# A change to a kernel

A Trainium2 kernel in raw Bass. Each change is traced through the code before it is run; then its result is given, and at the end why.

## The inputs

From the reference program:

~~~python
D_MODEL = 1024
BATCH = 1
SEQ = 1024
DEPTH = 1
DEC_BATCH = 8
DEC_SEQ = 8
PAST_LEN = 4096
PAGE_SIZE = 128
MLA_HEADS = 8
NOPE_DIM = 64
ROPE_DIM = 32
V_DIM = 64
Q_LORA = 384
KV_LORA = 256
MLA_WIDTH = MLA_HEADS * V_DIM
MLA_SCALE = (NOPE_DIM + ROPE_DIM) ** -0.5
ROPE_THETA = 10000.0
Q_BLOCK = 128
CONV_DIM = D_MODEL // 2
CONV_WIDTH = 3
MEM_LEN = 256
X_HEADS = 4
X_HEAD_DIM = 128
X_WIDTH = X_HEADS * X_HEAD_DIM
X_SCALE = X_HEAD_DIM ** -0.5
N_BRANCH = 3
NORM_EPS = 1e-6
DEEPNORM_ALPHA = (2 * DEPTH) ** 0.25
DEEPNORM_BETA = (8 * DEPTH) ** -0.25
NEG_INF = -1e30
SPLIT_SIZES = (Q_LORA, KV_LORA, ROPE_DIM, MLA_WIDTH,
               CONV_DIM, CONV_DIM, CONV_DIM, CONV_DIM,
               X_WIDTH, X_WIDTH, N_BRANCH * D_MODEL)
IN_COLS = int(sum(SPLIT_SIZES))
SPLIT_POINTS = tuple(int(v) for v in np.cumsum(SPLIT_SIZES)[:-1])
kernel_name = "hybrid_mla_shortconv_memxattn_step"
~~~

The reference program's inputs, by name, type and shape:

~~~text
x_prompt: float32 [1, 1024, 1024]
x_sample: float32 [8, 8, 1024]
mem_prompt: float32 [1, 256, 1024]
cache_ckv: float32 [1, 320, 128, 256]
cache_kr: float32 [1, 320, 128, 32]
cache_conv: float32 [1, 8, 2, 512]
cache_mem_k: float32 [1, 8, 256, 4, 128]
cache_mem_v: float32 [1, 8, 256, 4, 128]
page_table: int32 [8, 32]
w_in: float32 [1, 1024, 7328]
q_norm_g: float32 [1, 384]
kv_norm_g: float32 [1, 256]
w_uq: float32 [1, 384, 768]
w_uk: float32 [1, 256, 8, 64]
w_uv: float32 [1, 256, 8, 64]
conv_w: float32 [1, 3, 512]
w_mk: float32 [1, 1024, 512]
w_mv: float32 [1, 1024, 512]
w_p_mla: float32 [1, 512, 1024]
w_p_conv: float32 [1, 512, 1024]
w_p_x: float32 [1, 512, 1024]
w_o: float32 [1, 1024, 1024]
ln_g: float32 [1, 1024]
ln_b: float32 [1, 1024]
~~~

## The kernel

This version passes the check below. Parts that the changes do not touch are left out, as marked.

~~~python
from contextlib import ExitStack
import numpy as np
import concourse.bass as bass
from concourse import mybir
F32 = mybir.dt.float32
F32R = mybir.dt.float32r
I32 = mybir.dt.int32
ALU = mybir.AluOpType
ACT = mybir.ActivationFunctionType
AX = mybir.AxisListType.X
P = 128
BANK = 512
TOP = 229344
D = 1024
KT = D // P
# ... lines 16 to 20 left out
NT = NPT + 1
# ... lines 22 to 24 left out
QK = NOPE + ROPE
HALF = ROPE // 2
QL, KVL = 384, 256
QT, CT = QL // P, KVL // P
MLAW, CONVD, XH, XD = H * VD, D // 2, 4, 128
# ... lines 30 to 35 left out
NEG = -1e30
C_ZM = LAT
C_B = C_ZM + MLAW
C_C = C_B + CONVD
C_H = C_C + CONVD
C_ZC = C_H + CONVD
C_QX = C_ZC + CONVD
C_ZX = C_QX + XW
C_G = C_ZX + XW
KV_EARLY, KV_MID, DEC_SPACE = 2, 3, 61088
PIECES = [(0, 384), (384, 352), (736, 352)]
NP = len(PIECES)
PW = T // 4
KH = KT // 2
B11, T1, T3, T4, T2, B21, B22 = range(7)
GW = PW // 2
def rows(i):
    return P if i < NPT else NS
def f32(ap):
    return ap.bitcast(F32)
class Map:
    def __init__(self, nc, at):
        self.nc, self.at = nc, at
    def __call__(self, name, shape, dt=F32):
        n = 4
        for s in shape[1:]:
            n *= s
        t = self.nc.alloc_sbuf_tensor_at(name, shape, dt, offset=self.at)
        self.at += (n + 31) // 32 * 32
        return t
def project_latents(nc, ps, a, k, at):
    m = Map(nc, k["low"])
    xs, junk = m("p1_xs", [P, 2, D]), m("p1_junk", [P, QL])
    W = LAT + XW
    m = Map(nc, k["high"])
    RAW, CUT = 7, 256
    wr = m("p1_wr", [P, RAW, LAT])
    NW = 2 * KT
    def width(u):
        return LAT if u < KT else XW
    m = Map(nc, k["top"])
    k["uq"], k["ukv"] = m("p2_uq", [P, QT, H * QK]), m("p2_kv", [P, 2, CT, H * VD])
    k["uq_in"] = k["sem"]("p2_uq_in")
    m = Map(nc, at)
    xh, xl = m("p1_xh", [P, KT, T], F32R), m("p1_xl", [P, KT, T], F32R)
    w_at = m.at
    whl, wll = m("p1_whl", [P, KT, LAT], F32R), m("p1_wll", [P, KT, LAT], F32R)
    whq, wlq = m("p1_whq", [P, KT, XW], F32R), m("p1_wlq", [P, KT, XW], F32R)
    k["w_end"] = m.at
    def halves(u):
        return (whl, wll, u) if u < KT else (whq, wlq, u - KT)
    assert w_at + 4 * (2 * QT * H * QK + 4 * CT * H * VD) <= w_at + 8 * KT * LAT
    m = Map(nc, w_at)
    k["uqh"], k["uql"] = m("p2_uqh", [P, QT, H * QK], F32R), m("p2_uql", [P, QT, H * QK], F32R)
    k["kvh"], k["kvl"] = m("p2_kvh", [P, 2, CT, H * VD], F32R), m("p2_kvl", [P, 2, CT, H * VD], F32R)
    k["qkv_at"] = m.at
    uqh, uql, kvh, kvl = k["uqh"], k["uql"], k["kvh"], k["kvl"]
    m = Map(nc, k["low"])
    gq, gkv = m("p2_gq", [P, QT]), m("p2_gkv", [P, KVL])
    ms, rt = m("p2_ms", [P, NT, 2]), m("p2_rt", [P, NT, 2])
    rstd = m("p2_rstd", [P, NT, 2])
    krt, krs = m("p2_krt", [P, NT, ROPE]), m("p2_krs", [P, NT, ROPE])
    k["kr"] = m("p2_kr", [P, NT, ROPE])
    k["qkv_low"] = m.at
    tok, kr = k["tok"], k["kr"]
    SETS = 8
    size = 4 * 4 * GW
    places = [at - (4 - z) * size for z in range(4)] + [k["qkv_at"] + z * size for z in range(3)] + [k["w_end"]]
    t_raw = [Map(nc, where)(f"p1_t_raw{z}", [P, 4, GW]) for z, where in enumerate(places)]
    assert k["qkv_at"] + 3 * size <= w_at + 8 * KT * LAT and k["w_end"] + size <= k["top"] - 4 * 3 * P
    NGR = 4 * KH
    def t_set(n):
        return (n % 4, n // 4) if n < NGR // 2 else (4 + n % 4, (n - NGR // 2) // 4)
    def t_place(n):
        return (n % (NGR // 2)) // 2, n // (NGR // 2), slice(n % 2 * GW, (n % 2 + 1) * GW)
    w_in = a["w_in"][0]
    with ExitStack() as c:
        sem = lambda n: k["sem"]("p1_" + n)
        x_stored = sem("x_stored")
        got, mean, root, rs, normed = sem("got"), sem("mean"), sem("root"), sem("rs"), sem("normed")
        kr_step, uq_step, w_split, kv_split, kv_low = (sem("kr_step"), sem("uq_step"), sem("w_split"), sem("kv_split"),
# ... lines 117 to 122 stand in the diff
        wh_done, wl_done = sem("wh_done"), sem("wl_done")
        lat_done, squared, kept = sem("lat_done"), sem("squared"), sem("kept")
        qx_done, qx_kept, zeroed = sem("qx_done"), sem("qx_kept"), sem("zeroed")
        t_step = sem("t_step")
        t_out = [sem(f"t_out{z}") for z in range(SETS)]
        block = c.enter_context(nc.Block())
        @block.sync
        def _(sp):
            sp.dma_start(k["ident"][:, :], a["ident"]).then_inc(consts, 16)
            def w_dma(u):
                if u >= RAW:
                    sp.wait_ge(wl_done, u - RAW + 1)
                    if u - RAW < KT:
                        sp.wait_ge(wl2_done, u - RAW + 1)
                src = w_in[u % KT * P:(u % KT + 1) * P]
                src = src[:, 0:LAT] if u < KT else src[:, C_QX:C_QX + XW]
                sp.dma_start(wr[:, u % RAW, 0:width(u)], src).then_inc(w_got[u % RAW], 16)
            def t_store(n):
                z, _ = t_set(n)
                kt, pp, cols = t_place(n)
                cols = slice(pp * PW + cols.start, pp * PW + cols.stop)
                sp.wait_ge(t_step, 4 * (n + 1))
                sp.dma_start(k["t_kept"][:, :, kt, cols].rearrange("b p w -> p b w"), t_raw[z][:, :, :]
                             ).then_inc(t_out[z], 16)
            def b_store(n):
                blk, part, pp = n // 4, n // 2 % 2, n % 2
                kh, th = ((0, 0), (1, 0), (1, 1))[blk]
                tiles = -((2 * pp + th + 1) * -PW // P)
                sp.wait_ge((xh_done, xl_done)[part], tiles)
                src = (xh, xl)[part][:, kh * KH:(kh + 1) * KH, (2 * pp + th) * PW:(2 * pp + th + 1) * PW]
                sp.dma_start(k["x_kept"][(B11, B21, B22)[blk]][part][:, :, pp * PW:(pp + 1) * PW], f32(src)
                             ).then_inc(x_stored, 16)
            def x_dma(i):
# ... lines 156 to 167 stand in the diff
                if i < 6:
                    w_dma(KT + 2 * i - 4)
                    w_dma(KT + 2 * i - 3)
                if 5 <= i < 8:
                    b_store(4 * (i - 5))
                    b_store(4 * (i - 5) + 2)
            sp.dma_start(k["uq"][:, :, :], a["w_uq"][0].rearrange("(t p) n -> p t n", p=P)).then_inc(k["uq_in"], 16)
            sp.dma_start(k["ukv"][:, 0], a["w_uk"][0].rearrange("(t p) h n -> p t (h n)", p=P)).then_inc(k["uq_in"], 16)
            sp.dma_start(k["ukv"][:, 1], a["w_uv"][0].rearrange("(t p) h n -> p t (h n)", p=P)).then_inc(k["uq_in"], 16)
            for n in range(4):
                t_store(n)
            sp.wait_ge(turned, NT)
            sp.dma_start(gq[:, :], a["q_norm_g"][0].rearrange("(t p) -> p t", p=P),
                         allow_slow_non_contiguous=True).then_inc(got, 16)
            sp.dma_start(gkv[:, :], a["kv_norm_g"].broadcast_to([P, KVL])).then_inc(got, 16)
            sp.wait_ge(wl_done, NW)
            sp.dma_start(k["cos"][:, :, :], a["cos"]).then_inc(got, 16)
            sp.dma_start(k["sin"][:, :, :], a["sin"]).then_inc(got, 16)
            sp.dma_start(k["causal"][:, :], a["causal"]).then_inc(got, 16)
            for n in range(4, NGR // 2):
                t_store(n)
            for n in range(1, 12, 2):
                b_store(n)
                if n >= 5:
                    t_store((NGR + n - 5) // 2)
            for n in range(NGR // 2 + 4, NGR):
                t_store(n)
            sp.wait_ge(x_stored, 16 * 12)
            for z in range(4, SETS):
                sp.wait_ge(t_out[z], 32)
        @block.tensor
        def _(pe):
# ... lines 200 to 221 stand in the diff
                    for n, (x, w) in enumerate(((xh, whl), (xh, wll), (xl, whl))):
# ... lines 223 to 233 stand in the diff
            pe.wait_ge(xl_done, NT)
            pe.wait_ge(wh_done, NW)
            pe.wait_ge(wl_done, NW)
            for h in range(XH):
                for n, (t0, tn) in enumerate(PIECES):
                    g = h * NP + n
                    if g >= 4:
                        pe.wait_ge(qx_kept, g - 3)
                    wc = slice(h * P, (h + 1) * P)
                    for t in range(KT):
                        for j, (w, x) in enumerate(((whq, xh), (whq, xl), (wlq, xh))):
                            last = pe.matmul(ps[:, g % 4, 0:tn], w[:, t, wc], x[:, t, t0:t0 + tn],
                                             start=(t == 0 and j == 0), stop=(t == KT - 1 and j == 2))
                    last.then_inc(qx_done, 1)
        @block.scalar
        def _(act):
            def x_hi(i):
                r = rows(i)
                act.wait_ge(turned, i + 1)
                src = ps[:, 2 * (i % 2):2 * (i % 2) + 2, :].rearrange("p b (j w) -> p (b j) w", w=P)
                nc.scalar.activation(xh[:, :, i * P:i * P + r], src[:, :, 0:r], ACT.Copy).then_inc(xh_done, 1)
            def w_hi(u):
                hi, _, t = halves(u)
                act.wait_ge(w_got[u % RAW], 16 * (u // RAW + 1))
                nc.scalar.activation(hi[:, t, :], wr[:, u % RAW, 0:width(u)], ACT.Copy).then_inc(wh_done, 1)
            def squares(i):
                r = rows(i)
                act.wait_ge(kept, i + 1)
                if i:
                    act.wait_ge(squared, 2 * i)
                nc.scalar.activation(junk[0:r, :], k["tok"][0:r, i, 0:QL], ACT.Square,
                                     accum_out=k["ssq"][0:r, i, 0:1]).then_inc(squared, 1)
                act.wait_ge(squared, 2 * i + 1)
# ... lines 267 to 280 stand in the diff
                    w_hi(KT + 2 * i + 1)
                squares(i)
            act.wait_ge(mean, 1)
            nc.scalar.activation(rt[:, :, :], ms[:, :, :], ACT.Sqrt).then_inc(root, 1)
            act.wait_ge(lat_done, NT)
            act.wait_ge(k["uq_in"], 48)
            for j in range(2):
                nc.scalar.activation(kvh[:, j], k["ukv"][:, j], ACT.Copy).then_inc(kv_split, 1)
            for h in range(XH):
                for n, (t0, tn) in enumerate(PIECES):
                    g = h * NP + n
                    act.wait_ge(qx_done, g + 1)
                    if h == 1 and n == 0:
                        for z in range(4):
                            act.wait_ge(t_out[z], 32)
                    pn = min(tn, SEQ - t0)
                    last = nc.scalar.activation(k["qx"][:, h, t0:t0 + pn], ps[:, g % 4, 0:pn], ACT.Copy, scale=X_SCALE)
                    if pn < tn:
                        last = nc.scalar.activation(k["qx_s"][:, h, :], ps[:, g % 4, pn:tn], ACT.Copy, scale=X_SCALE)
                    last.then_inc(qx_kept, 1)
        @block.vector
        def _(dve):
            dve.memset(k["ssq"][NS:P, NT - 1, :], 1.0).then_inc(zeroed, 2)
            def w_lo(t):
                dve.wait_ge(wh_done, t + 1)
                dve.tensor_tensor(wll[:, t, CUT:LAT], wr[:, t % RAW, CUT:LAT], f32(whl[:, t, CUT:LAT]), ALU.subtract
                                  ).then_inc(wl2_done, 1)
            def x_lo(i):
                r = rows(i)
                dve.wait_ge(xh_done, i + 1)
                src = ps[:, 2 * (i % 2):2 * (i % 2) + 2, :].rearrange("p b (j w) -> p (b j) w", w=P)
                tok = slice(i * P, i * P + r)
                dve.tensor_tensor(xl[:, :, tok], src[:, :, 0:r], f32(xh[:, :, tok]), ALU.subtract).then_inc(xl_done, 1)
            def make(n):
                z, again = t_set(n)
                kt, pp, cols = t_place(n)
                dve.wait_ge(xl_done, NT if pp else 5)
                if again:
                    dve.wait_ge(t_out[z], 16 * again)
                elif n < 4:
                    dve.wait_ge(wl_done, NW)
                by_block = lambda x: f32(x[:, :, :]).rearrange("p (k t) (z h w) -> p t k z h w", k=2, z=2, h=2)[
                    :, kt, :, pp, :, cols]
                f = t_raw[z]
                dve.tensor_tensor(f[:, :, :].rearrange("p (k h) w -> p k h w", k=2), by_block(xh), by_block(xl), ALU.add
                                  ).then_inc(t_step, 1)
                dve.wait_ge(t_step, 4 * n + 1)
                dve.tensor_tensor(f[:, 0:2, :], f[:, 1:4:2, :], f[:, 0:2, :], ALU.subtract).then_inc(t_step, 1)
                dve.wait_ge(t_step, 4 * n + 2)
                dve.tensor_tensor(f[:, 3, :], f[:, 3, :], f[:, 0, :], ALU.subtract).then_inc(t_step, 1)
# ... lines 331 to 347 stand in the diff
                        make(n)
            dve.wait_ge(squared, 2 * NT)
            for j, n in ((0, QL), (1, KVL)):
                last = dve.tensor_scalar(ms[:, :, j:j + 1], k["ssq"][:, :, j:j + 1], 1.0 / n, EPS, ALU.mult, ALU.add)
            last.then_inc(mean, 1)
            dve.wait_ge(root, 1)
            dve.reciprocal(rstd[:, :, :], rt[:, :, :]).then_inc(rs, 1)
            dve.wait_ge(rs, 1)
            dve.wait_ge(got, 80)
            for i in range(NT):
                r = rows(i)
                dve.tensor_scalar(tok[0:r, i, 0:QL], tok[0:r, i, 0:QL], rstd[0:r, i, 0:1], None, ALU.mult)
                dve.scalar_tensor_tensor(out=tok[0:r, i, QL:QL + KVL], in0=tok[0:r, i, QL:QL + KVL],
                                         scalar=rstd[0:r, i, 1:2], in1=gkv[0:r, :], op0=ALU.mult,
                                         op1=ALU.mult).then_inc(normed, 1)
                if i % 2 and i >= 3:
                    make(NGR // 2 + i // 2 - 1)
            uq = k["uq"]
            dve.wait_ge(k["uq_in"], 48)
            for t in range(QT):
                dve.tensor_scalar(uq[:, t, :], uq[:, t, :], gq[:, t:t + 1], None, ALU.mult).then_inc(uq_step, 1)
            make(NGR // 2 + 3)
            for t in range(QT):
                dve.wait_ge(uq_step, t + 1)
                dve.tensor_copy(uqh[:, t, :], uq[:, t, :]).then_inc(w_split, 1)
            make(NGR // 2 + 4)
            for t in range(QT):
                dve.wait_ge(w_split, t + 1)
                dve.tensor_tensor(uql[:, t, :], uq[:, t, :], f32(uqh[:, t, :]), ALU.subtract)
            make(NGR // 2 + 5)
            raw = tok[:, :, QL + KVL:LAT]
            for tt, r in ((slice(0, NPT), P), (slice(NPT, NT), NS)):
                dve.tensor_tensor(krt[0:r, tt], raw[0:r, tt], k["cos"][0:r, tt], ALU.mult)
                dve.tensor_tensor(krs[0:r, tt, 0:HALF], raw[0:r, tt, HALF:ROPE], k["sin"][0:r, tt, 0:HALF], ALU.mult)
                dve.tensor_tensor(krs[0:r, tt, HALF:ROPE], raw[0:r, tt, 0:HALF], k["sin"][0:r, tt, HALF:ROPE],
                                  ALU.mult).then_inc(kr_step, 1)
            dve.wait_ge(kr_step, 2)
            dve.tensor_tensor(kr[:, 0:NPT], krt[:, 0:NPT], krs[:, 0:NPT], ALU.add)
            dve.tensor_tensor(kr[0:NS, NPT], krt[0:NS, NPT], krs[0:NS, NPT], ALU.add)
            make(NGR // 2 + 6)
            dve.wait_ge(normed, NT)
            dve.tensor_copy(k["cn"][:, :], tok[0:NS, NPT, QL:QL + KVL])
            make(NGR // 2 + 7)
        @block.gpsimd
        def _(pool):
            for u in range(NW):
                hi, lo, t = halves(u)
                pool.wait_ge(wh_done, u + 1)
                mine = slice(0, CUT if u < KT else XW)
                nc.gpsimd.tensor_tensor(lo[:, t, mine], wr[:, u % RAW, mine], f32(hi[:, t, mine]), ALU.subtract
                                        ).then_inc(wl_done, 1)
            pool.wait_ge(lat_done, NT)
            for j in range(2):
                pool.wait_ge(kv_split, j + 1)
                nc.gpsimd.tensor_tensor(kvl[:, j], k["ukv"][:, j], f32(kvh[:, j]), ALU.subtract).then_inc(kv_low, 1)
HEAD_PARTS = (2, 0, 3, 1)
def make_qkv(nc, ps, a, k, at):
    uqh, uql, kvh, kvl, kr, tok = k["uqh"], k["uql"], k["kvh"], k["kvl"], k["kr"], k["tok"]
    assert at <= k["qkv_at"] - 4 * (2 * QT * H * QK + 4 * CT * H * VD)
    ch = Map(nc, at)("p2_ch", [P, 2, QT, P], F32R)
    m = Map(nc, k["qkv_low"])
    t1, t2 = m("p2_t1", [P, H, ROPE]), m("p2_t2", [P, H, ROPE])
    cl = m("p2_cl", [P, 2, QT, P], F32R)
    assert m.at <= k["high"]
    gh, gl = k["gh"], Map(nc, k["qkv_at"])("p2_gl", [P, CT, SEQ], F32R)
    kT = k["kT"]
    m = Map(nc, k["qkv_at"] + 2 * 4 * 2 * (QT + CT) * P)
    qh, ql = m("p3_qh", [QK, 2, SEQ], F32R), m("p3_ql", [QK, 2, SEQ], F32R)
    kh, kl = m("p3_kh", [QK, 2, SEQ], F32R), m("p3_kl", [QK, 2, SEQ], F32R)
    k["split"] = qh, ql, kh, kl
    k["split_at"] = k["qkv_at"] + 2 * 4 * 2 * (QT + CT) * P
    assert m.at <= k["top"] - 4 * 3 * P
    order = [NPT] + list(range(NPT))
    LAST = NPT
    with ExitStack() as c:
        sem = lambda n: k["sem"]("p2_" + n)
        out = k["stored"][0]
        turned, ch_done, cl_done = sem("turned"), sem("ch_done"), sem("cl_done")
        q_done, k_done, v_done = sem("q_done"), sem("k_done"), sem("v_done")
        q_kept, k_kept, v_kept = sem("q_kept"), sem("k_kept"), sem("v_kept")
# ... lines 428 to 431 left out
        def head_ends(n):
            part = HEAD_PARTS[n]
            cols = slice((part % 2) * BANK, (part % 2 + 1) * BANK)
            bank = (2, 3, 0, 1)[n]
            if part < 2:
                return ps[0:QK, bank, :], [qh[:, 0, cols]], [ql[:, 0, cols]]
            return (ps[0:ROPE, bank, :], [kh[NOPE:QK, s, cols] for s in range(2)],
                    [kl[NOPE:QK, s, cols] for s in range(2)])
        def key_ends(u):
            cols = slice(u // 4 * BANK, (u // 4 + 1) * BANK)
            return kT[:, u % 4, cols], kh[0:NOPE, 0, cols], kl[0:NOPE, 0, cols]
# ... lines 443 to 452 left out
        def _(pe):
            def turn(p):
                i = order[p]
                r, s = rows(i), p % 2
                if p >= 2:
                    pe.wait_ge(ch_done, p - 1)
                    pe.wait_ge(cl_done, p - 1)
                for t in range(QT + CT):
                    at_ = (2 * s, t * P) if t < QT else (2 * s + 1, (t - QT) * P)
                    last = pe.transpose(ps[:, at_[0], at_[1]:at_[1] + r], tok[0:r, i, t * P:(t + 1) * P],
                                        k["ident"][0:r, 0:r])
                if i == NPT:
                    last = pe.transpose(ps[0:ROPE, 2 * s + 1, CT * P:CT * P + r], kr[0:r, i, :], k["ident"][0:r, 0:r])
                last.then_inc(turned, 1)
            def queries(p):
                r, s = rows(order[p]), p % 2
# ... lines 469 to 472 left out
                for half in range(2):
                    cols = slice(half * 4 * QK, (half + 1) * 4 * QK)
                    for t in range(QT):
                        for n, (x, w) in enumerate(((ch, uqh), (ch, uql), (cl, uqh))):
                            last = pe.matmul(ps[0:r, 4 + half, 0:4 * QK], x[:, s, t, 0:r], w[:, t, cols],
                                             start=(t == 0 and n == 0), stop=(t == QT - 1 and n == 2))
                last.then_inc(q_done, 1)
            def values(p):
                if p > 1:
                    pe.wait_ge(v_kept, p - 1)
                tokens = slice((p - 1) * P, p * P)
# ... lines 484 to 488 left out
            def keys(u):
# ... lines 490 to 493 left out
                tokens = slice(u // 4 * BANK, (u // 4 + 1) * BANK)
                pair = slice(u % 4 * P, (u % 4 + 1) * P)
# ... lines 496 to 509 left out
            turn(0)
            for p in range(LAST):
                turn(p + 1)
# ... lines 513 to 529 left out
        def _(act):
            def hi(p):
                i = order[p]
                r, s = rows(i), p % 2
# ... lines 534 to 545 left out
            def keep_q(p):
                i = order[p]
                r = rows(i)
                act.wait_ge(q_done, p + 1)
                for half in range(2):
                    cols = slice(half * 4 * QK, (half + 1) * 4 * QK)
                    last = nc.scalar.activation(k["q"][:, i, cols] if i < NPT else k["q_s"][:, cols],
# ... lines 553 to 590 left out
        def _(dve):
            def lo(p):
                r, s = rows(order[p]), p % 2
# ... lines 594 to 599 left out
                if p:
                    tokens = slice((p - 1) * P, p * P)
                    last = dve.tensor_tensor(gl[:, :, tokens], c1, f32(gh[:, :, tokens]), ALU.subtract)
                last.then_inc(cl_done, 1)
            def rope(p):
                i = order[p]
                r = rows(i)
# ... lines 607 to 640 left out
def prompt_attention(nc, ps, a, k, at):
    m = Map(nc, k["y_at"])
    k["w_mk"] = m("p4_w_mk", [P, KT, XW])
    k["mem"] = Map(nc, k["top"])("p4_mem", [P, MEM // P, D])
# ... lines 645 to 658 left out
    def turns(g):
        h = g // 4 + 1
        return [("turn", h, part) for part in ((1,), (2, 3), (0,), ())[g % 4]] if g < NB and h < H else []
# ... lines 662 to 666 left out
    def chunks(g):
# ... lines 668 to 670 left out
    for g in range(NB + LAG):
        ring += chunks(g - LAG)[:2] + by_pe(g) + chunks(g - LAG)[2:]
# ... lines 673 to 681 left out
    with ExitStack() as c:
        sem = lambda n: k["sem"]("p3_" + n)
# ... lines 684 to 690 left out
        def wait_out(eng, item):
            if item[0] == "turn":
# ... lines 693 to 695 left out
        def turn_ends(item):
            _, n, part = item
            cols = slice((part % 2) * BANK, (part % 2 + 1) * BANK)
            if part < 2:
                return ps[0:QK, 4 + place[item] % 2, :], qh[:, n % 2, cols], ql[:, n % 2, cols]
            raw = k["kT"][n % 2 * NOPE:(n % 2 + 1) * NOPE, n // 2, cols]
            return raw, kh[0:NOPE, n % 2, cols], kl[0:NOPE, n % 2, cols]
# ... lines 703 to 712 left out
        def _(pe):
            def turn(item):
                _, n, part = item
                p = place[item]
                if p >= 2:
                    wait_out(pe, ring[p - 2])
                for j in range(4):
                    i = (part % 2) * 4 + j
                    src = k["q"][:, i, n * QK:(n + 1) * QK]
                    last = pe.transpose(ps[0:QK, 4 + p % 2, j * P:(j + 1) * P], src, k["ident"][:, :])
                last.then_inc(turned, 1)
# ... lines 724 to 733 left out
            def scores(n):
# ... lines 735 to 742 left out
                q = slice(i * P, (i + 1) * P)
# ... lines 744 to 763 left out
            for g in range(NB + LAG):
                if g < NB:
                    scores(2 * g)
                if not pairs(g - LAG):
                    scores(2 * g + 1)
                    for item in by_pe(g):
                        turn(item)
                for x, pair in enumerate(pairs(g - LAG)):
# ... lines 772 to 775 left out
                    if x == 0:
                        for item in by_pe(g):
                            turn(item)
# ... lines 779 to 784 left out
        def _(act):
# ... lines 786 to 814 left out
            for g in range(NB + LAG + 1):
                mine = [item for item in chunks(g - LAG) if chunk_no[item] % 2 == 0]
# ... lines 817 to 829 left out
        def _(dve):
# ... lines 831 to 864 left out
            for g in range(NB + LAG + 1):
                mine = [item for item in chunks(g - LAG) if chunk_no[item] % 2 == 1]
# ... lines 867 to 891 left out
S, LAG, AHEAD, NSC, IN_FLIGHT = 4, G, 6, G + 4, 4
ROWK, NH, NAT, RAWR = 8, NG // 2, 10, 4
RPP = PAGE // ROWK
def decode_space(nc, k, at):
# ... lines 896 to 899 left out
    e["rows"] = m("p5_rows", [P, NH], I32)
# ... lines 901 to 920 left out
def turn_key_group(dve, e, n):
    h, part = n // 2, slice(n % 2 * 4, n % 2 * 4 + 4)
# ... lines 923 to 933 left out
def gather_pages(nc, a, e, h):
# ... lines 935 to 938 left out
    nc.gpsimd.indirect_dma_start(e["raw_c"][:, raw_slot(h), :, :].rearrange("p a c -> p (a c)"), None, rows_in,
                                 bass.IndirectOffsetOnAxis(e["rows"][:, h:h + 1], 0),
                                 bounds_check=RPP * a["cache_ckv"].shape[1] - 1).then_inc(e["raw_in"][raw_slot(h)], 16)
def gather_rotary(nc, a, e, h):
    rows_in = a["cache_kr"].rearrange("o n (p a) c -> (o n p) (a c)", a=ROWK)
    nc.gpsimd.indirect_dma_start(e["raw_r"][:, h % RAWR, :], None, rows_in,
                                 bass.IndirectOffsetOnAxis(e["rows"][:, h:h + 1], 0),
                                 bounds_check=RPP * a["cache_kr"].shape[1] - 1).then_inc(e["raw_r_in"][h % RAWR], 16)
def cross_prompt(nc, ps, a, k, at, e, clear_old):
# ... lines 948 to 967 left out
    with ExitStack() as c:
        sem = lambda n: k["sem"]("p4_" + n)
# ... lines 970 to 972 left out
        lat_done, lat_kept = sem("lat_done"), sem("lat_kept")
# ... lines 974 to 982 left out
        def _(sp):
            sp.dma_start(e["row_in"][:, :], a["row_in"]).then_inc(pages_in, 16)
            sp.dma_start(w[1][:, :, :], a["w_mv"][0].rearrange("(t p) n -> p t n", p=P)).then_inc(w_got, 16)
            for j in range(ROWK):
                src = a["page_table"].rearrange("b (q j) -> j (b q)", j=ROWK)[j:j + 1, :].broadcast_to([RPP, NH])
                sp.dma_start(e["rows"][RPP * j:RPP * (j + 1), :], src, allow_slow_non_contiguous=True).then_inc(pages_in, 16)
# ... lines 989 to 1003 left out
        def _(pe):
# ... lines 1005 to 1010 left out
            def memory(kind, low, chunks):
                for t in chunks:
# ... lines 1013 to 1041 left out
            last.then_inc(lat_done, 1)
# ... lines 1043 to 1131 left out
        def _(dve):
            by_seq = lambda x: x.rearrange("p b (h w) -> p h b w", w=DECS)
            def mem_low(z):
                dve.wait_ge(mh_done, z + 1)
                cols = slice(2 * z, 2 * z + 2)
                dve.tensor_tensor(memTl[:, cols, :], ps[:, z, :].rearrange("p (t w) -> p t w", w=MEM),
                                  f32(memTh[:, cols, :]), ALU.subtract).then_inc(ml_done, 1)
# ... lines 1139 to 1162 left out
            dve.tensor_scalar(e["rows"][:, :], e["rows"][:, :], float(RPP), e["row_in"][:, :], ALU.mult, ALU.add
                              ).then_inc(rows_done, 1)
            dve.wait_ge(lat_done, 1)
# ... lines 1166 to 1213 left out
def load_x(sp, k, late, blk, part):
    sp.dma_start(f32(late["x"][blk][part][:, :, :]), k["x_kept"][blk][part]).then_inc(late["x_in"][blk], 16)
def split_high(nc, act, e, n):
    blk = T_ORDER[n]
    hi, lo = e["x"][blk]
    act.wait_ge(e["x_in"][blk], e["x_all"][blk])
# ... lines 1220 to 1224 left out
def late_space(nc, k, e, at, dec_at):
# ... lines 1226 to 1238 left out
    x_in = [k["sem"](f"p7_x_in{z}") for z in range(3)]
    late["x_in"] = {blk: x_in[z] for z, part in enumerate(X_PARTS) for blk in part}
    late["x_all"] = {blk: 16 * sum(1 if b in T_ORDER else 2 for b in part) for part in X_PARTS for blk in part}
# ... lines 1242 to 1251 left out
def decode_attention(nc, ps, a, k, at, e, late, clear_old):
    R = H * DECS
# ... lines 1254 to 1267 left out
    on, pair_id = m("p5_on", [P, KVL]), m("p5_pair_id", [P, R])
# ... lines 1269 to 1277 left out
    with ExitStack() as c:
        sem = lambda n: k["sem"]("p5_" + n)
# ... lines 1280 to 1310 left out
        def _(pe):
# ... lines 1312 to 1325 left out
            def scores(n, part):
                b, new = n // G, n % G == G - S
                x = key_slot(n)
                cols = lambda i, f: ps[f * R:(f + 1) * R, bank_at(n) + i, 0:S * 64].rearrange("p (x w a) -> p x a w", x=S, a=2)
# ... lines 1330 to 1336 left out
                for d in part:
                    for f in range(2):
                        for i in range(4):
                            rows = slice(32 * i, 32 * (i + 1))
                            last = pe.matmul(cols(i, f), q_rows[rows, b % 2, d, :],
                                             kT[rows, x:x + S, 2 * f:2 * f + 2, d, :], start=(d == 0), stop=False,
# ... lines 1343 to 1345 left out
                for f in range(2):
                    for i in range(4):
                        rows = slice(32 * i, 32 * (i + 1))
                        last = pe.matmul(cols(i, f), qrope[rows, b, :], rT[rows, x:x + S, 2 * f:2 * f + 2, :],
# ... lines 1350 to 1601 left out
def merge_groups():
# ... lines 1603 to 1607 left out
    for br in BRANCHES:
        groups += [("gate", br, d, C_G + br * D + d * P) for d in range(0, KT, 2)]
# ... lines 1610 to 1617 left out
def merge_space(nc, k, at, late):
# ... lines 1619 to 1638 left out
    e["s_done"], e["w_hi"], e["w_lo"] = k["sem"]("p7_s_done"), k["sem"]("p7_w_hi"), k["sem"]("p7_w_lo")
# ... lines 1640 to 1672 left out
def w_high(nc, act, e, q):
    wait_source(act, e, q)
    nc.scalar.activation(e["w"][:, q % NW, 0], w_source(e, q), ACT.Copy).then_inc(e["w_hi"], 1)
def w_low(nc, pool, e, q):
    pool.wait_ge(e["w_hi"], q + 1)
    nc.gpsimd.tensor_tensor(e["w"][:, q % NW, 1], w_source(e, q), f32(e["w"][:, q % NW, 0]), ALU.subtract
                            ).then_inc(e["w_lo"], 1)
def w_sum(dve, e, g, i):
    n = 2 * g
    first, second = e["sums"]
    if i == S1:
        wait_raw(dve, e, n + 1)
        wait_raw(dve, e, n)
        if g:
            dve.wait_ge(e["w_lo"], NPROD * (g - 1) + S3 + 1)
        op = dve.tensor_tensor(first[:, :, :], raw_half(e, n, 1), raw_half(e, n + 1, 1), ALU.add)
    elif i == S2:
        if g:
            dve.wait_ge(e["w_lo"], NPROD * (g - 1) + S4 + 1)
        dve.wait_ge(e["s_done"], 4 * g + 1)
        op = dve.tensor_tensor(second[:, :, :], first[:, :, :], raw_half(e, n, 0), ALU.subtract)
    elif i == S3:
        dve.wait_ge(e["w_lo"], NPROD * g + S1 + 1)
        dve.wait_ge(e["s_done"], 4 * g + 2)
        op = dve.tensor_tensor(first[:, :, :], raw_half(e, n, 0), raw_half(e, n, 1), ALU.subtract)
    else:
        dve.wait_ge(e["w_lo"], NPROD * g + S2 + 1)
        op = dve.tensor_tensor(second[:, :, :], raw_half(e, n + 1, 0), second[:, :, :], ALU.subtract)
    op.then_inc(e["s_done"], 1)
def wait_raw_free(sp, e, n):
# ... lines 1703 to 1705 left out
    if old < RU1:
        g = old // 2
        sp.wait_ge(e["s_done"], 4 * g + 3 + old % 2)
        sp.wait_ge(e["w_lo"], NPROD * g + (A22 if old % 2 else A11) + 1)
    else:
        sp.wait_ge(e["w_lo"], NQ1 + 2 * (old - RU1) + 2)
def cross_decode(nc, ps, a, k, at, e):
# ... lines 1713 to 1718 left out
    R = P // XH
# ... lines 1720 to 1733 left out
    with ExitStack() as c:
        sem = lambda n: k["sem"]("p6_" + n)
# ... lines 1736 to 1763 left out
        def _(pe):
            def turn(b):
                pe.wait_ge(kv_in[b], 32)
                if b >= 2:
                    pe.wait_ge(kt_low, b - 1)
                    pe.wait_ge(kt_high, b - 1)
                for h in range(XH):
                    for j in range(MT):
                        last = pe.transpose(ps[:, 2 * (b % 2) + h // 2, (h % 2) * MEM + j * P:(h % 2) * MEM + (j + 1) * P],
                                            kv(b)[:, 0, j, h * P:(h + 1) * P], k["ident"][:, :])
                last.then_inc(k_turned, 1)
# ... lines 1775 to 1814 left out
            for r in range(DECB + 4):
                in_step(((r, turn), (r - 1, scores), (r - 2, turn_probs), (r - 3, values), (r - 4, turn_out)))
# ... lines 1817 to 1892 left out
def merge(nc, ps, a, k, e):
# ... lines 1894 to 1909 left out
    raw_o = slabs("p8_raw_o", ring_at[:2], [P, D])
# ... lines 1911 to 1915 left out
    oh = slabs("p8_oh", [block_at(B21, 0) + 4 * D * t for t in range(6)] + [block_at(T3, 1) + 4 * D * t for t in range(2)],
               [P, D], F32R)
    ol = slabs("p8_ol", [k["y_at"] + 4 * D * t for t in range(KT)], [P, D], F32R)
    t = Map(nc, set0[0])
    g_b, b_b = t("p8_g", [P, D]), t("p8_b", [P, D])
    xr, hb = t("p8_x", [P, 2, D]), t("p8_h", [P, 2, D])
# ... lines 1922 to 1924 left out
    w_o = Map(nc, e["wr_at"])("p8_w_o", [P, KT, D])
    two = [(slice(half * NS, (half + 1) * NS), slice(half * BANK, (half + 1) * BANK)) for half in range(2)]
# ... lines 1927 to 1934 left out
    slot0 = [4 * sum(n_slots[kind] for kind in kinds[:g]) for g in range(NGRP)]
# ... lines 1936 to 1938 left out
    def banks(g, chain):
        lo = (2 * (g % 2), 4, 6)[chain]
        return slice(lo, lo + 2)
# ... lines 1942 to 1945 left out
    def cols(ap, half):
# ... lines 1947 to 1953 left out
    with ExitStack() as c:
        sem = lambda n: k["sem"]("p7_" + n)
        w_hi, w_lo = e["w_hi"], e["w_lo"]
        prod_done = sem("prod_done")
        kept = {0: sem("s1_kept"), 1: sem("p5_kept"), 2: sem("u2_kept")}
# ... lines 1959 to 1986 left out
        def wait_gates(eng, places):
            for z in places:
                eng.wait_ge(g_out[z], 16 * sum(s % RST == z for s in range(4 * (NGRP - GATES))))
        def dest(g, o, second=0):
            tile, half = tile_half(o)
            if kinds[g] == "c":
                return cols(co[:, tile, :], half)
# ... lines 1994 to 2001 left out
        def _(sp):
            def store_gate(g, o):
# ... lines 2004 to 2010 left out
                sp.dma_start(cols(k["g_kept"][br, d + tile], half), slots[:, s % RST]).then_inc(g_out[s % RST], 16)
# ... lines 2012 to 2077 left out
            sp.dma_start(g_b[:, :], a["ln_g"].broadcast_to([P, D])).then_inc(ln_in, 16)
            sp.dma_start(b_b[:, :], a["ln_b"].broadcast_to([P, D])).then_inc(ln_in, 16)
# ... lines 2080 to 2082 left out
            def r_dma(i):
# ... lines 2084 to 2090 left out
                sp.dma_start(xr[0:rows(i), i % 2, :], x_src(i, "x_prompt", "x_sample")).then_inc(r_in[i % 2], 16)
# ... lines 2092 to 2094 left out
            sp.wait_ge(w_lo, NQ)
# ... lines 2096 to 2101 left out
            for i in range(NT):
# ... lines 2103 to 2105 left out
                if i < NT - 1:
                    sp.dma_start(x_src(i, "y_p", "y_s"), hb[0:rows(i), i % 2, :]).then_inc(out[i % 2], 16)
# ... lines 2108 to 2114 left out
        def _(pe):
            def product(g, i):
                q = NPROD * g + i
                if g == 0:
                    if X_OF[i] in T_ORDER:
                        pe.wait_ge(e["t_low"], T_ORDER.index(X_OF[i]) + 1)
                    else:
                        pe.wait_ge(e["x_in"][X_OF[i]], e["x_all"][X_OF[i]])
# ... lines 2123 to 2126 left out
                elif i == S2:
                    pe.wait_ge(kept[0], g + 1)
                elif i == A12 and g:
                    pe.wait_ge(added[0], g)
                elif i == S3:
                    pe.wait_ge(kept[2], g + 1)
                elif i == S4:
                    pe.wait_ge(kept[1], g + 1)
                elif i == A22:
                    pe.wait_ge(added[1], g + 1)
                pe.wait_ge(w_hi, q + 1)
                pe.wait_ge(w_lo, q + 1)
# ... lines 2139 to 2150 left out
            for p in range(NJ):
                bi = p // KT
                q = NQ1 + p
                pe.wait_ge(w_hi, q + 1)
                pe.wait_ge(w_lo, q + 1)
# ... lines 2156 to 2176 left out
            for i in range(NT):
                r = rows(i)
# ... lines 2179 to 2196 left out
                for t in range(KT):
# ... lines 2198 to 2202 left out
                    mine = slice(i * P, i * P + r)
# ... lines 2204 to 2209 left out
        def _(act):
            def keep(g, i):
                if g:
                    act.wait_ge(added[(0, 1, 2)[i]], g)
                nc.scalar.activation(temp[i][:, :, :], sums(g, CHAIN[i]), ACT.Copy).then_inc(kept[i], 1)
# ... lines 2215 to 2277 left out
            for i in range(NT):
                r = rows(i) if i < NT - 1 else P
# ... lines 2280 to 2288 left out
        def _(dve):
            def add(g, o):
                chain, i, part = ((2, A12, 0), (0, S3, 1), (1, S4, 2))[o]
                dve.wait_ge(prod_done, NPROD * g + i + 1)
                dve.wait_ge(kept[part], g + 1)
# ... lines 2294 to 2297 left out
            def finish(g, o):
# ... lines 2299 to 2307 left out
                if kind == "z":
# ... lines 2309 to 2316 left out
                    y = cols(y, half)
                    dve.tensor_tensor(y, v, y, ALU.mult).then_inc(used, 2)
                elif kind == "b":
                    y = cols(co[:, tile, :], half)
# ... lines 2321 to 2370 left out
            def lower(q):
                if NW <= q < NQ:
                    dve.wait_ge(w_hi, q + 1)
                    if q == NW:
                        dve.wait_ge(w_lo, NW)
                    dve.tensor_tensor(w[:, q % NW, 1], w_source(e, q), f32(w[:, q % NW, 0]), ALU.subtract
                                      ).then_inc(w_lo, 1)
# ... lines 2378 to 2468 left out
            for i in range(NT):
                last_tile = i == NT - 1
                r, s = rows(i) if not last_tile else P, i % 2
                one = lambda v: v[0:r, s:s + 1]
                width, g_w, b_w = (BANK, g_two, b_two) if last_tile else (D, g_b, b_b)
# ... lines 2474 to 2506 left out
        def sem(name):
            sems.append(nc.alloc_semaphore(name=name))
            return sems[-1]
# ... lines 2510 to 2551 left out
        before = len(sems)
# ... lines 2553 to 2582 left out
_OUTS = [("y_p", (1, SEQ, D)), ("y_s", (DECB, DECS, D)), ("new_ckv_p", (1, 1, SEQ, KVL)),
# ... lines 2584 to 2600 left out
~~~

## The check

Each version is built for the chip and then run in the instruction-level simulator with its race detector on. The run must end, and the outputs must be finite and agree with the reference within bounds. A version can fail by a data race, a semaphore race, a deadlock, NaN or inf, wrong values, a read of memory that it has not written, or a refusal by the build. The simulator fills memory that was never written with NaN and refuses most reads of bytes that still belong to an earlier tile.

## Change 1, to the kernel above

~~~diff
--- before.py
+++ after.py
@@ -117,6 +117,10 @@
                                                        sem("kv_low"))
         consts = sem("consts")
         x_in = [sem("x_in0"), sem("x_in1")]
+        def x_parts(i):
+            return [slice(0, D // 2), slice(D // 2, D)] if i == 0 else [slice(0, D)]
+        def x_need(i, part):
+            return 16 * (sum(len(x_parts(j)) for j in range(i % 2, i, 2)) + part + 1)
         w_got = [sem(f"w_in{j}") for j in range(RAW)]
         wl2_done = sem("wl2_done")
         turned, xh_done, xl_done = sem("turned"), sem("xh_done"), sem("xl_done")
@@ -156,12 +160,11 @@
                 if i >= 2:
                     sp.wait_ge(turned, i - 1)
                 src = a["x_prompt"][0, i * P:(i + 1) * P] if i < NPT else a["x_sample"].rearrange("b s d -> (b s) d")
-                sp.dma_start(xs[0:rows(i), i % 2, :], src).then_inc(x_in[i % 2], 16)
+                for cols in x_parts(i):
+                    sp.dma_start(xs[0:rows(i), i % 2, cols], src[:, cols]).then_inc(x_in[i % 2], 16)
             x_dma(0)
-            for u in range(4):
-                w_dma(u)
             x_dma(1)
-            for u in range(4, KT):
+            for u in range(KT):
                 w_dma(u)
             for i in range(2, NT):
                 x_dma(i)
@@ -200,22 +203,24 @@
             pe.wait_ge(consts, 16)
             def turn(i):
                 r = rows(i)
-                pe.wait_ge(x_in[i % 2], 16 * (i // 2 + 1))
                 if i >= 2:
                     pe.wait_ge(xh_done, i - 1)
                     pe.wait_ge(xl_done, i - 1)
                 for t in range(KT):
+                    if t % (KT // len(x_parts(i))) == 0:
+                        pe.wait_ge(x_in[i % 2], x_need(i, t // (KT // len(x_parts(i)))))
                     last = pe.transpose(ps[:, 2 * (i % 2) + t // 4, (t % 4) * P:(t % 4) * P + r],
                                         xs[0:r, i % 2, t * P:(t + 1) * P], k["ident"][0:r, 0:r])
                 last.then_inc(turned, 1)
-            def latents(i):
+            def latents(i, chunks):
                 r, b = rows(i), 4 + 2 * (i % 2)
                 tok = slice(i * P, i * P + r)
-                pe.wait_ge(xh_done, i + 1)
-                pe.wait_ge(xl_done, i + 1)
-                if i >= 2:
-                    pe.wait_ge(kept, i - 1)
-                for t in range(KT):
+                if 0 in chunks:
+                    pe.wait_ge(xh_done, i + 1)
+                    pe.wait_ge(xl_done, i + 1)
+                    if i >= 2:
+                        pe.wait_ge(kept, i - 1)
+                for t in chunks:
                     if i == 0:
                         for half_done in (wh_done, wl_done, wl2_done):
                             pe.wait_ge(half_done, t + 1)
@@ -223,11 +228,17 @@
                         on = dict(start=(t == 0 and n == 0), stop=(t == KT - 1 and n == 2))
                         pe.matmul(ps[0:r, b, 0:QL], x[:, t, tok], w[:, t, 0:QL], **on)
                         last = pe.matmul(ps[0:r, b + 1, 0:LAT - QL], x[:, t, tok], w[:, t, QL:LAT], **on)
-                last.then_inc(lat_done, 1)
+                if KT - 1 in chunks:
+                    last.then_inc(lat_done, 1)
             turn(0)
             turn(1)
-            for i in range(NT):
-                latents(i)
+            for t in range(KT):
+                latents(0, [t])
+                latents(1, [t])
+                if t == 3 or t == 5:
+                    turn(2 + (t - 3) // 2)
+            for i in range(2, NT):
+                latents(i, range(KT))
                 if i + 2 < NT:
                     turn(i + 2)
             pe.wait_ge(xh_done, NT)
@@ -267,14 +278,15 @@
                 nc.scalar.activation(junk[0:r, 0:KVL], k["tok"][0:r, i, QL:QL + KVL], ACT.Square,
                                      accum_out=k["ssq"][0:r, i, 1:2]).then_inc(squared, 1)
             x_hi(0)
-            for u in range(4):
+            w_hi(0)
+            x_hi(1)
+            for u in range(1, KT):
                 w_hi(u)
-            x_hi(1)
-            for u in range(4, KT):
-                w_hi(u)
+            x_hi(2)
+            x_hi(3)
             act.wait_ge(zeroed, 2)
             for i in range(NT):
-                if i + 2 < NT:
+                if 2 <= i < NT - 2:
                     x_hi(i + 2)
                 if i < 4:
                     w_hi(KT + 2 * i)
@@ -331,17 +343,18 @@
                 dve.wait_ge(t_step, 4 * n + 3)
                 dve.tensor_tensor(f[:, 2, :], f[:, 2, :], f[:, 3, :], ALU.subtract).then_inc(t_step, 1)
             x_lo(0)
-            for t in range(4):
+            w_lo(0)
+            x_lo(1)
+            for t in range(1, KT):
                 w_lo(t)
-            x_lo(1)
-            for t in range(4, KT):
-                w_lo(t)
+            x_lo(2)
+            x_lo(3)
             for i in range(NT):
                 r, b = rows(i), 4 + 2 * (i % 2)
                 dve.wait_ge(lat_done, i + 1)
                 dve.tensor_copy(k["tok"][0:r, i, 0:QL], ps[0:r, b, 0:QL])
                 dve.tensor_copy(k["tok"][0:r, i, QL:LAT], ps[0:r, b + 1, 0:LAT - QL]).then_inc(kept, 1)
-                if i + 2 < NT:
+                if 2 <= i < NT - 2:
                     x_lo(i + 2)
                 if i >= 5:
                     for n in (2 * (i - 5), 2 * (i - 5) + 1):
~~~

### Trace

1. The diff, hunk by hunk.
- Hunk 1 adds `x_parts(i)` (two column halves for i == 0, else one slice) and `x_need(i, part)`, counts for `x_in[i % 2]`.
- Hunk 2: `x_dma` issues one DMA per part into `xs`, each adding 16 to `x_in[i % 2]`. Both x tiles now precede all eight `w_dma` calls.
- Hunk 3: `turn` waits per part. `latents(i, chunks)` can run in pieces on banks 4 to 7.
- Hunk 4: `lat_done` rises only with chunk 7. Latents 0 and 1 interleave, with turns 2 and 3 placed after t = 3 and t = 5.
- Hunk 5: the scalar order becomes x_hi(0), w_hi(0), x_hi(1), w_hi(1..7), x_hi(2), x_hi(3), and loop calls to `x_hi` start at i = 2.
- Hunk 6: the vector order is changed the same way for `x_lo` and `w_lo`.

2. Sizes. LAT = 384 + 256 + 32 = 672 and KT = 8. With SEQ 1024 and 64 sample rows, NPT = 8 and NT = 9. `PIECES` end at 1088, which agrees.

3. Count arithmetic for `x_in`. `x_need(0,0)` = 16·(0+0+1) = 16, and `x_need(0,1)` = 32. `x_need(1,0)` = 16. `x_need(2,0)` = 16·(2+0+1) = 48, and `x_need(8,0)` = 16·(2+1+1+1+1) = 96. Increments on x_in0 total 32 after tile 0, 48 after tile 2 and 96 after tile 8. The totals match. In `turn(0)`, `KT // 2` = 4, so waits stand at t = 0 (part 0) and t = 4 (part 1). Columns t*128 for t 0..3 lie in 0..511, which is part 0's slice. For other tiles the only wait is at t = 0.

4. Can the wait for 16 be met by something other than part 0's data? The issue code is `for cols in x_parts(i): sp.dma_start(...).then_inc(x_in[i % 2], 16)`. For i = 0 it issues two DMAs back to back with no wait between them, both on x_in0. The Trainium skill (DMA: Bandwidth & Descriptors) says that each of up to 16 SDMA engines posts its own +1 when its share lands. It adds that with two DMAs in flight on one semaphore a wait can pass early, because the later one's increments fill the count, and that completion is not FIFO per issuing engine. Each half is 128 rows by 512 columns, so each runs on 16 engines. Say ten engines have finished both halves (20 increments) while six have finished neither. Then x_in0 is at 20, `pe.wait_ge(x_in[0], 16)` passes, and the rows of six engines in columns 0..511 have not landed. The transposes of t = 0..3 then read them. Does anything else hold the tensor engine back? Before this it waited only on `consts`, which counts the identity DMA; i = 0 skips the xh/xl waits. Nothing closes this.

5. Does the surrounding code ever use a partial count over several DMAs in flight? `got` is waited on at 80, which is all five DMAs. `uq_in` is waited on at 48, all three, and `x_stored` at 16·12, all twelve. `t_out[z]` is waited on at 16 by `make` before it can release the second store through `t_step`. The old `x_in` had tile 2 issued only after `turned` ≥ 1, itself after the wait for 16. So the intermediate wait at 16 is a new form. Tile 2's DMA still comes after `turned` ≥ 1, after both waits, so only tile 0 is exposed.

6. Do the interleaved latents corrupt each other's sums? Latents 0 uses b = 4 and 5, latents 1 uses 6 and 7. `start` is set only at t == 0, n == 0, once per bank. Clearing covers one bank, so the groups are independent. Turns 2 and 3 use banks 0,1 and 2,3, disjoint from all four.

7. Are banks 0,1 free for turn(2)? It waits `xh_done` ≥ 1 and `xl_done` ≥ 1, from x_hi(0) and x_lo(0), which read those banks. Turn(3) waits for 2 on each, so banks 2,3 are free too.

8. Is there a cycle? Chunk 0 needs wh, wl and wl2 at 1, and `latents(1,[0])` needs xh and xl at 2: x_hi(1) and x_lo(1) follow w_hi(0) and w_lo(0). w_hi(7) needs `w_dma(7)`, which needs wl and wl2 at 1. x_dma(2) needs turned 1, x_dma(3) turned 2, x_dma(4) turned 3, and turn(2) comes after chunk 3. x_dma(5) needs turned 4, and turn(3) comes after chunk 5, which uses only weights already issued. x_hi(2) and x_hi(3) precede w_hi(8). `w_dma(15)` waits wl_done ≥ 9, supplied by GpSimd's subtraction after w_hi(8), which runs once x_hi(3) has run, which needs tile 3, already issued. No cycle.

9. Middle and end of the loops. The scalar loop at i = 2 does x_hi(4), with turned ≥ 5 from turn(4) after latents(2). Latents(2) needs xh and xl at 3 and kept ≥ 1, all available. i = 6 does x_hi(8), and the guard stops at i < 7. Every tile 0..8 is covered once in both engines. Later `b_store(0)` needs 3 tiles, present. `lat_done` rises at chunk 7 in order 0, 1, 2..8, matching `dve.wait_ge(lat_done, i + 1)`.

10. Weight slots: `wr` slot 0 is overwritten by u = 7 after wl_done ≥ 1 and wl2_done ≥ 1, both of which follow the scalar copy. That is closed.

11. Weighing. The bank sharing, the slot reuse and the ordering across engines hold. What remains is step 4: the wait for 16 on x_in0 can be met by increments of either of two unordered DMAs. It is present in the first wait on tile 0, whatever the timing, and a race detector would be expected to name it as a semaphore race before any stale data shows. The forecast is a semaphore race.

Verdict before the run: it fails with a semaphore race (chance of passing: 6 in 100).

### Result

The version failed with a semaphore race.

~~~text
SemaphoreRace: PE (I-223) waits for semaphore $123 p1_x_in0 >= 16, which can be met by SP (I-98) (incremented it to 16) and also by SP (I-99) (incremented it to 32): on hardware the wait may pass after either.
~~~

## Trying a fix

Step 4 found this fault: the PE's I-223 is its wait for 16 on p1_x_in0, and SP's I-98 and I-99 are tile 0's two half loads. The first half needs a semaphore of its own; the second stays on x_in0.

~~~diff
--- before.py
+++ after.py
@@ -118,8 +118,9 @@
         consts = sem("consts")
         x_in = [sem("x_in0"), sem("x_in1")]
+        x_half = sem("x_half")
         def x_parts(i):
             return [slice(0, D // 2), slice(D // 2, D)] if i == 0 else [slice(0, D)]
-        def x_need(i, part):
-            return 16 * (sum(len(x_parts(j)) for j in range(i % 2, i, 2)) + part + 1)
+        def x_sem(i, part):
+            return x_half if part + 1 < len(x_parts(i)) else x_in[i % 2]
         w_got = [sem(f"w_in{j}") for j in range(RAW)]
         wl2_done = sem("wl2_done")
@@ -161,6 +162,6 @@
                     sp.wait_ge(turned, i - 1)
                 src = a["x_prompt"][0, i * P:(i + 1) * P] if i < NPT else a["x_sample"].rearrange("b s d -> (b s) d")
-                for cols in x_parts(i):
-                    sp.dma_start(xs[0:rows(i), i % 2, cols], src[:, cols]).then_inc(x_in[i % 2], 16)
+                for part, cols in enumerate(x_parts(i)):
+                    sp.dma_start(xs[0:rows(i), i % 2, cols], src[:, cols]).then_inc(x_sem(i, part), 16)
             x_dma(0)
             x_dma(1)
@@ -209,5 +210,5 @@
                 for t in range(KT):
                     if t % (KT // len(x_parts(i))) == 0:
-                        pe.wait_ge(x_in[i % 2], x_need(i, t // (KT // len(x_parts(i)))))
+                        pe.wait_ge(x_sem(i, t // (KT // len(x_parts(i)))), 16 * (i // 2 + 1))
                     last = pe.transpose(ps[:, 2 * (i % 2) + t // 4, (t % 4) * P:(t % 4) * P + r],
                                         xs[0:r, i % 2, t * P:(t + 1) * P], k["ident"][0:r, 0:r])
~~~

The first half alone raises the new semaphore to 16. On x_in0 the second half gives 16 and tile 2 gives 32, issued only after turned reaches 1, so each count has one source; tile 8 needs 80. The new risk is one more semaphore, whose room rests on left-out lines. A second fault hidden in the reordered scalar, vector and tensor streams is possible, but their waits recount without a cycle. A pass is likely. Chance of passing: 87 in 100.

The patched version passed the check.

The run confirms that the counts and waits are sound as patched; the patched version was not run on a chip. The patch cures the fault: each half of tile 0 has its own count, and the turn can still begin on the first half. It gives up none of the change, only adds one semaphore, for which the pass shows there is room. The printed waits on `got` and `uq_in` ask for full totals, so neither needs mending.

## Why change 1 failed

The rule that decides the case is in the message, and the Trainium skill (DMA: Bandwidth & Descriptors) gives the mechanism: a count below the total of DMAs in flight together does not say which of them has landed. Before the change tile 0 was one DMA, and tile 2's was issued only after `turned` had reached 1, so each count on `x_in[0]` had one source.

By that page a chip could be harmed: the transposes of t = 0 to 3 could read `xs` rows that have not landed (not run). The page records stale reads from this pattern on trn2.

The trace in hindsight. The forecast of a semaphore race was right, and step 4 decided it. Its example holds: ten engines done with both halves give 20, which passes 16 while six engines' rows are missing. Step 3's counts recount to 16, 32, 48 and 96, but matching totals do not settle which DMA supplied them. Step 5 correctly confines the exposure to tile 0. The patched version keeps the interleaved latents and the new `x_hi` and `x_lo` order, so its pass supports steps 6 to 10 in the simulator only. The stale read in step 4 is not run.

To carry over. When a change splits one DMA into pieces so that a consumer can start on the first, check that no other piece raises the semaphore of that first wait, unless its increment is ordered after the wait or after the increments that the wait counts. Pieces that are waited for together may share a semaphore if the wait asks for their full total; a wait for less than the total of unordered DMAs on one semaphore names no particular piece.
